# A change to a kernel

A Trainium2 kernel in Tile for eight cores. Each change is traced through the code before it is run; then its result is given, and at the end why.

## The inputs

From the reference program:

~~~python
D_MODEL = 1024
BATCH = 1
SEQ = 512
DEPTH = 2
MIX_WIDTH = D_MODEL
A_HEADS = 6
A_QK_DIM = 32
A_V_DIM = 2 * A_QK_DIM
A_WIDTH = A_HEADS * A_V_DIM
POOL_WINDOWS = (2, 4, 8, 16)
POOL_GROUP_DIM = 64
POOL_GROUPS = len(POOL_WINDOWS)
POOL_WIDTH = POOL_GROUPS * POOL_GROUP_DIM
C_HEADS = 6
C_KV_GROUPS = 2
C_HEADS_PER_GROUP = C_HEADS // C_KV_GROUPS
C_HEAD_DIM = 64
C_WIDTH = C_HEADS * C_HEAD_DIM
C_KV_WIDTH = C_KV_GROUPS * C_HEAD_DIM
CMP_BLOCK = 32
CMP_STRIDE = 16
SEL_BLOCK = 64
N_SEL = 16
WINDOW = 512
N_BRANCH = 3
FORCED_SCORE = 1.0e4
D_FF = 4 * D_MODEL
ROPE_THETA = 10000.0
LN_EPS = 1e-5
RMS_EPS = 1e-6
ALPHA = (2 * DEPTH) ** 0.25
BETA = (8 * DEPTH) ** -0.25
Q_BLOCK = 128
NSA_Q_BLOCK = 64
N_IN = sum(IN_SPLITS)
kernel_name = "hymba_diffattn_pool_nsa_deepnorm"
_drawn_inputs = setup_float32
def setup_float32(seed: int = 0) -> dict:
    key = jax.random.key(0)
    ks = jax.random.split(key, 22)
    def nrm(k, shape, s):
        return jax.random.normal(k, shape, jnp.float32) * s
    return {
        'x': nrm(ks[0], (BATCH, SEQ, D_MODEL), 1.0),
        'w_in': nrm(ks[1], (DEPTH, D_MODEL, N_IN), D_MODEL ** -0.5),
        'lam_q1': nrm(ks[2], (DEPTH, A_QK_DIM), 0.1),
        'lam_k1': nrm(ks[3], (DEPTH, A_QK_DIM), 0.1),
        'lam_q2': nrm(ks[4], (DEPTH, A_QK_DIM), 0.1),
        'lam_k2': nrm(ks[5], (DEPTH, A_QK_DIM), 0.1),
        'subln_g': 1.0 + nrm(ks[6], (DEPTH, A_V_DIM), 0.02),
        'w_pool': nrm(ks[7], (DEPTH, POOL_GROUPS, POOL_GROUP_DIM, POOL_GROUP_DIM), POOL_GROUP_DIM ** -0.5),
        'pool_scale': 1.0 + nrm(ks[8], (DEPTH, POOL_WIDTH), 0.1),
        'cmp_pe_k': nrm(ks[9], (DEPTH, CMP_BLOCK, C_HEAD_DIM), 0.1),
        'cmp_pe_v': nrm(ks[10], (DEPTH, CMP_BLOCK, C_HEAD_DIM), 0.1),
        'w_cmp_k': nrm(ks[11], (DEPTH, CMP_BLOCK, C_HEAD_DIM, C_HEAD_DIM), (CMP_BLOCK * C_HEAD_DIM) ** -0.5),
        'w_cmp_v': nrm(ks[12], (DEPTH, CMP_BLOCK, C_HEAD_DIM, C_HEAD_DIM), (CMP_BLOCK * C_HEAD_DIM) ** -0.5),
        'w_out': nrm(ks[13], (DEPTH, MIX_WIDTH, D_MODEL), BETA * MIX_WIDTH ** -0.5),
        'ln1_g': 1.0 + nrm(ks[14], (DEPTH, D_MODEL), 0.02),
        'ln1_b': nrm(ks[15], (DEPTH, D_MODEL), 0.02),
        'w_up': nrm(ks[16], (DEPTH, D_MODEL, D_FF), D_MODEL ** -0.5),
        'w_down': nrm(ks[17], (DEPTH, D_FF, D_MODEL), BETA * D_FF ** -0.5),
        'ln2_g': 1.0 + nrm(ks[18], (DEPTH, D_MODEL), 0.02),
        'ln2_b': nrm(ks[19], (DEPTH, D_MODEL), 0.02),
    }
def setup_float32(seed=0):
    import zlib
    import numpy as np
    out = dict(_drawn_inputs(seed))
    spreads = {}
    factors = {'lam_q1': 2.785,
     'lam_k1': 3.65,
     'lam_q2': 4.552,
     'subln_g': 8.0,
     'pool_scale': 2.735,
     'cmp_pe_k': 8.0,
     'cmp_pe_v': 3.469}
    for name, (base, spread) in spreads.items():
        noise = np.random.default_rng([zlib.crc32(name.encode()), seed]).standard_normal(out[name].shape)
        drawn = base * np.exp(spread * noise) if base else spread * noise
        out[name] = __import__('jax').numpy.asarray(drawn.astype(out[name].dtype))
    for name, factor in factors.items():
        out[name] = (out[name] * factor).astype(out[name].dtype)
    return out
def setup_inputs():
    return {k: jnp.asarray(v).astype(jnp.bfloat16) for k, v in setup_float32(0).items()}
~~~

## The kernel

This version passes the check below. Parts that the changes do not touch are left out, as marked.

~~~python
import math
import ml_dtypes
import numpy as np
from concourse import mybir
import concourse.bass as bass
BF = mybir.dt.bfloat16
F32 = mybir.dt.float32
AF = mybir.ActivationFunctionType
OP = mybir.AluOpType
AX = mybir.AxisListType
T = 512
D = 1024
DEPTH = 2
ALPHA = (2 * DEPTH) ** 0.25
LN_EPS = 1e-5
RMS_EPS = 1e-6
NEG = -1e30
BIG = 3.0e38
GROUPS = [list(range(8))]
def input_shard_spec():
    eight = ("core_a", "core_b", "hbm")
    return {
        "w_up": (None, None, eight),
        "w_down": (None, eight, None),
    }
class InOrder:
    def __init__(self, tc, eng):
        self._tc, self._eng = tc, eng
    def __getattr__(self, name):
        fn = getattr(self._eng, name)
        def call(*a, **k):
            ins = fn(*a, **k)
            self._tc.keep_in_program_order(ins)
            return ins
        return call
class Packer:
    def __init__(self):
        self.parts, self.off, self.w = [], {}, 0
    def add(self, name, arr):
        arr = np.asarray(arr, np.float32)
        arr = arr.reshape(arr.shape[0], arr.shape[1], -1) if arr.ndim > 2 else arr
        self.off[name] = (self.w, arr.shape[-1])
        self.parts.append(arr)
        self.w += arr.shape[-1]
    def array(self):
        return np.concatenate(self.parts, axis=-1)
def per_core_tables():
# ... lines 48 to 52 left out
    def tab(dim):
        inv = 1.0 / (10000.0 ** (np.arange(0, dim, 2, dtype=np.float64) / dim))
        ang = tq * inv[None, None, :]
        return np.cos(ang), np.sin(ang)
# ... lines 57 to 66 left out
    def mask(tqq, n):
        tk = (8 * np.arange(n)[None, :] + r).reshape(1, 1, 8 * n)
        return np.where(tk <= tqq, 0.0, NEG)
# ... lines 70 to 78 left out
    pr, pj = p // 16, p % 16
    M = np.zeros((8, 128, 4, 4, 64), np.float32)
# ... lines 81 to 108 left out
def kernel(tc, ins, outs):
    nc = tc.nc
    out = outs[0]
    V, A, G, PE, SP = (InOrder(tc, e) for e in (nc.vector, nc.scalar, nc.gpsimd, nc.tensor, nc.sync))
# ... lines 113 to 120 left out
    with tc.sbuf_pool(name="sb", bufs=1) as sb, tc.sbuf_pool(name="wk", bufs=1) as wk, \
            tc.psum_pool(name="ps", bufs=1) as psp:
        cnt = [0]
        def S(shape, dt=BF, name=None):
            return sb.tile(shape, dt, name=name)
        BUFS = {"hr": 2, "xT": 2, "zb": 4, "xh": 2, "hid": 2, "part": 2, "lnt": 2, "lnst": 2, "lnjk": 2, "lnms": 2, "lnnv": 2, "lnrs": 2, "lny": 2,
                "sq": 2, "rst": 2, "Pt": 7, "PTC": 4, "PTA": 4, "Dg": 5, "rq": 4, "sm": 4, "rcp": 4}
        def W(shape, dt=BF, tag="w"):
            cnt[0] += 1
            return wk.tile(shape, dt, name=f"{tag}{cnt[0]}", tag=tag, bufs=BUFS.get(tag, 1))
        def P(nm, tag="S", dt=F32):
            cnt[0] += 1
            return psp.tile([128, 512 if dt == F32 else 1024], dt, name=f"P{nm}_{cnt[0]}", tag=f"b{tag}", bufs={"S": 3, "T": 3, "O": 2}[tag])
        xb = S([128, 512], name="xb")
        xv = ins["x"][0].rearrange("(i r) (n c) -> r n i c", r=8, n=2)
        for n in range(2):
            SP.dma_start(out=xb[64 * n:64 * n + 64, :], in_=xv[bass.ds(pid, 1), n].rearrange("o i c -> (o i) c"))
        ct = S([128, cb.shape[1]], name="ct")
        A.dma_start(out=ct[:], in_=cb_d[:, :])
        wT0 = S([128, 2, 8, 160], name="wT0")
        for h in range(2):
            v = ins["w_in"][0][:, 1280 * h:1280 * h + 1280].rearrange("(k p) (s c) -> s p k c", p=128, s=8)
            SP.dma_start(out=wT0[:, h], in_=v[bass.ds(pid, 1)].rearrange("o p k c -> (o p) k c"))
        wg = S([128, 2, 8, 18], name="wg")
        for l in range(DEPTH):
            A.dma_start(out=wg[:, l], in_=ins["w_in"][l].rearrange("(k p) c -> p k c", p=128)[:, :, 2560:2578])
        lnv = S([4, 4, 2, 256], name="lnv")
        for k, nm in enumerate(("ln1_g", "ln1_b", "ln2_g", "ln2_b")):
            A.dma_start(out=lnv[:, k], in_=ins[nm][:, :].rearrange("l (n c) -> n l c", n=4))
        pct = S([128, pcb.shape[2]], name="pct")
        def C(name):
            o, w = co[name]
            return ct[:, o:o + w]
        def PC(name):
            o, w = pco[name]
            return pct[:, o:o + w]
        ident = C("ident")
        lamt = S([128, 4, 2, 32], name="lamt")
        prow = S([16, 64], name="prow")
# ... lines 160 to 167 left out
        def small_loads():
            gated(pct[0:1, 0:1], pct[:], pc_d[bass.ds(pid, 1)].rearrange("o p f -> (o p) f"), xT[0:1, 0, 0:1])
            for kv, (pn, wn) in enumerate((("cmp_pe_k", "w_cmp_k"), ("cmp_pe_v", "w_cmp_v"))):
                wsrc = ins[wn][:, :, :, :].rearrange("l (a c) d e -> c d (l a) e", c=8)
                psrc = ins[pn][:, :, :].rearrange("l (a c) d -> c (l a) d", c=8)
                SP.dma_start(out=wc[0:64, kv].rearrange("p l a e -> p (l a) e"), in_=wsrc[bass.ds(pid, 1)].rearrange("o d a e -> (o d) a e"))
                SP.dma_start(out=prow[8 * kv:8 * kv + 8, :], in_=psrc[bass.ds(pid, 1)].rearrange("o a d -> (o a) d"))
            for kv in range(2):
                G.tensor_copy(wc[64:128, kv].rearrange("p l a e -> p (l a e)"), wc[0:64, kv].rearrange("p l a e -> p (l a e)"))
        def param_loads():
            SP.dma_start(out=qrow[0:2, 0:64], in_=ins["subln_g"][:, :])
            SP.dma_start(out=qrow[2:6, :], in_=ins["pool_scale"][:, :].rearrange("l (a p) -> (l a) p", p=128))
            for k, nm in enumerate(("lam_q1", "lam_k1", "lam_q2", "lam_k2")):
                SP.dma_start(out=lamt[:, k].rearrange("p a b -> p (a b)"), in_=ins[nm][:, :].flatten().partition_broadcast(128))
        def more_loads():
            for l in range(DEPTH):
                for gp in range(2):
                    SP.dma_start(out=wpool[64 * gp:64 * gp + 64, l], in_=ins["w_pool"][l].rearrange("(a g) c d -> g c a d", g=2)[gp])
            SP.dma_start(out=pairM[:], in_=pair_d[:, :])
            SP.dma_start(out=invc[:].rearrange("p a b -> p (a b)"), in_=inv_d[bass.ds(pid, 1)].rearrange("o p f -> (o p) f"))
        wout = [S([128, 8, 1024], name="wout")] * 2
        wup = [S([128, 8, 512], name="wup")] * 2
        wdn = [S([128, 4, 1024], name="wdn")] * 2
        lnp = S([128, 2, 4, 256], name="lnp")
        xr0 = S([128, 2, 256], name="xr0")
        w1 = {nm: S([128, 2, 8, n], name=f"win{nm}") for nm, n in (("a", 512), ("b", 384), ("c", 384))}
        def gated(cell, o_ap, i_ap, gate):
            G.tensor_copy(cell, gate)
            SP.dma_start(out=o_ap, in_=i_ap)
        def load_wout(l, gate, part=None):
            w = ins["w_out"][l]
            for k0, k1 in (((0, 2),), ((2, 5),), ((0, 2), (2, 5)))[2 if part is None else part]:
                gated(wout[l][0:1, k0, 0:1], wout[l][:, k0:k1, :], w[128 * k0:128 * k1, :].rearrange("(k p) c -> p k c", p=128), gate)
            for g in range(0 if part == 0 else 2):
                r0 = 640 + 192 * g
                gated(wout[l][64 * g:64 * g + 1, 5, 0:1], wout[l][64 * g:64 * g + 64, 5:8, :], w[r0:r0 + 192, :].rearrange("(j e) c -> e j c", e=64), gate)
        def load_ffn(l, gate, which=("up", "down")):
            for kk in range(2 if "up" in which else 0):
                gated(wup[l][0:1, 4 * kk, 0:1], wup[l][:, 4 * kk:4 * kk + 4], ins["w_up"][l].rearrange("(k p) c -> p k c", p=128)[:, 4 * kk:4 * kk + 4], gate)
            for kk in range(2 if "down" in which else 0):
                gated(wdn[l][0:1, 2 * kk, 0:1], wdn[l][:, 2 * kk:2 * kk + 2], ins["w_down"][l].rearrange("(k p) c -> p k c", p=128)[:, 2 * kk:2 * kk + 2], gate)
        def load_win1(nm, gate, hs=(0, 1)):
            src = ins["w_in"][1].rearrange("(k p) c -> p k c", p=128)
            pieces = {"a": ((0, 0, 384, 896), (1, 0, 2048, 2560)), "b": ((0, 0, 0, 384), (1, 0, 1408, 1792)),
                      "c": ((0, 0, 896, 1280), (1, 0, 1280, 1408), (1, 128, 1792, 2048))}[nm]
            for h, o, a, b in pieces:
                if h not in hs:
                    continue
                gated(w1[nm][0:1, h, 0, o:o + 1], w1[nm][:, h, :, o:o + b - a], src[:, :, a:b], gate)
        VS = [S([128, 512], name=f"VS{l}") for l in range(DEPTH)]
        t1k = S([128, 384], name="t1k")
        t2k = S([128, 384], name="t2k")
        qC = S([128, 3, 2, 2, 32], name="qC")
        kcp = S([128, 2, 32], F32, name="kcp")
        epsl = S([128, 2], F32, name="epsl")
        V.memset(epsl[:, 0:1], LN_EPS)
        V.memset(epsl[:, 1:2], RMS_EPS)
        G.memset(t1k[64:128, 256:384], 0.0)
        G.memset(t2k[64:128, 256:384], 0.0)
        G.memset(qC[:], 0.0)
        G.memset(kcp[:], 0.0)
        PJ = S([128, 8, 160], name="PJ")
        KT = S([128, 8, 5, 64], name="KT")
        VL = S([128, 4, 512], name="VL")
        VH = S([128, 4, 384], name="VH")
        KC = S([128, 8, 64], F32, name="KC")
        XA = S([128, 8, 8, 64], name="XA")
        XF = [S([128, 8, 8, 32], name=f"XF{H}") for H in range(2)]
        RC = [S([128, 2, 1024], name=f"RC{H}") for H in range(2)]
        FIN = [t[:].rearrange("p r k i -> p r (k i)") for t in XF]
        shared = [t[:] for t in (PJ, KT, VL, VH, KC, XA, *XF, *RC)]
        def transpose_x(zb, dst):
            pt = P("pt", "T", BF)
            for j in range(4):
                PE.transpose(pt[:, 128 * j:128 * j + 128], zb[:, 128 * j:128 * j + 128], ident)
            V.tensor_copy(dst[:].rearrange("p (n j) i -> p j n i", n=2), pt[:, 0:512].rearrange("p (j n i) -> p j n i", j=4, n=2))
        def keep_warm(n, src, tag="T"):
            wb = P("wb", tag)
            for _ in range(n):
                PE.matmul(wb[:], lhsT=src[:, 0:128], rhs=src, start=True, stop=True)
        def flat(t):
            return t[:].rearrange("p k i -> p (k i)")
        xT = W([128, 8, 64], tag="xT")
        transpose_x(xb, xT)
        def rope_mul(src, lo, hd, cos, sin, t1, t2, e1, e2):
            b, n = src.shape[1], src.shape[2]
            h2 = hd // 2
            def v4(ap, h):
                return ap.rearrange("p b (h e) -> p b h e", e=h)
# ... lines 257 to 262 left out
        class Norm:
            def __init__(self, acc, res, l, which):
                self.acc, self.res = acc, res
                self.g, self.b = lnp[:, l, 2 * which, :], lnp[:, l, 2 * which + 1, :]
            def s0(self):
                self.t = W([128, 256], F32, tag="lnt")
                self.st = W([128, 2], F32, tag="lnst")
                V.scalar_tensor_tensor(self.t[:], self.res, ALPHA, self.acc, OP.mult, OP.add, accum_out=self.st[:, 0:1])
                jk = W([128, 256], BF, tag="lnjk")
                A.activation(jk[:], self.t[:], AF.Square, accum_out=self.st[:, 1:2])
            def s1(self):
                self.pm = P("pm", "T")
                PE.matmul(self.pm[:, 0:2], lhsT=pairM[:], rhs=self.st[:], start=True, stop=True)
            def s2(self):
                self.ms = W([128, 1], F32, tag="lnms")
                V.tensor_copy(self.ms[:], self.pm[:, 0:1])
                nv = W([128, 1], F32, tag="lnnv")
                V.scalar_tensor_tensor(nv[:], self.ms[:], self.ms[:], self.pm[:, 1:2], OP.mult, OP.subtract)
                self.rs = W([128, 1], F32, tag="lnrs")
                A.activation(self.rs[:], nv[:], AF.Ln, scale=-1.0, bias=epsl[:, 0:1])
                A.activation(self.rs[:], self.rs[:], AF.Exp, scale=-0.5)
            def s3(self):
                self.y = W([128, 256], BF, tag="lny")
                V.scalar_tensor_tensor(self.y[:], self.t[:], self.ms[:], self.g, OP.subtract, OP.mult)
            def s4(self):
                self.zb = W([128, 256], BF, tag="zb")
                V.scalar_tensor_tensor(self.zb[:], self.y[:], self.rs[:], self.b, OP.mult, OP.add)
                return self.zb[:]
            def s5(self, dst):
                pt = P("pt", "T", BF)
                for j in range(2):
                    PE.transpose(pt[:, 128 * j:128 * j + 128], self.zb[:, 128 * j:128 * j + 128], ident)
                V.tensor_copy(dst.rearrange("p (n j) i -> p j n i", n=4), pt[:, 0:256].rearrange("p (j n i) -> p j n i", j=2, n=4))
        with tc.collective(replica_groups=GROUPS, shared_outs=shared, sems=32) as cc:
            sem = iter(cc.sems)
            def send(*parts):
                s = next(sem)
                inc, dsts = 0, []
                for dst, src, pat in parts:
                    inc += cc.remote_dma_broadcast_einops(dst, src, remote_sem=s, **pat)
                    dsts.append(dst)
                cc.wait_inc(s, inc, acquire=dsts)
            def gather_x():
                for n in range(2):
                    send((XA[:, :, 4 * n:4 * n + 4, :], xT[:, 4 * n:4 * n + 4, :], dict(repeat="R p k i -> S p R k i")))
            gather_x()
            prx = P("prx", "T")
            for H in range(2):
                for n in range(4):
                    o = 64 * (n // 2) + 32 * H
                    PE.matmul(prx[32 * n:32 * n + 32, 256 * H:256 * H + 256], lhsT=ident[:, o:o + 32], rhs=xb[:, 256 * (n % 2):256 * (n % 2) + 256],
                              start=(H == 0), stop=(H == 1))
            A.copy(xr0[:].rearrange("p h c -> p (h c)"), prx[:])
            for k in range(4):
                pl = P("pl", "T")
                PE.matmul(pl[:], lhsT=C("selN")[0:4, :], rhs=lnv[:, k].rearrange("n l c -> n (l c)"), start=True, stop=True)
                (A.copy if k % 2 else V.tensor_copy)(lnp[:, :, k, :], pl[:].rearrange("p (l c) -> p l c", l=2))
            keep_warm(3, flat(xT))
            small_loads()
            param_loads()
            load_wout(0, xT[0:1, 0, 0:1], 0)
            more_loads()
            def gate_matmul(l):
                pg = P("pg", "T")
                for k in range(8):
                    for h in range(2):
                        for g in range(2):
                            o = 32 * (2 * h + g)
                            PE.matmul(pg[o:o + 32, 0:9], lhsT=xT[:, k, 32 * h:32 * h + 32], rhs=wg[:, l, k, 9 * g:9 * g + 9], start=(k == 0), stop=(k == 7))
                return pg
            def gate_exp(pg):
                ge = W([128, 9], F32, tag="ge")
                V.tensor_scalar(ge[:], pg[:, 0:9], -1.0, 80.0, OP.mult, OP.min)
                A.activation(ge[:], ge[:], AF.Exp)
                return ge
            def gate_rec(ge):
                V.tensor_scalar(ge[:], ge[:], 1.0, None, OP.add)
                gates = W([128, 3, 3], F32, tag="gates")
                V.reciprocal(gates[:].rearrange("p j r -> p (j r)"), ge[:])
                V.tensor_tensor(gates[:, :, 0], gates[:, :, 0], PC("okr").to_broadcast([128, 3]), OP.mult)
                gb = W([128, 3, 3], tag="gateb")
                V.tensor_copy(gb[:].rearrange("p j r -> p (j r)"), gates[:].rearrange("p j r -> p (j r)"))
                pgc = P("pgc", "T")
                for br in range(2):
                    for h in range(2):
                        PE.matmul(pgc[64 * br:64 * br + 64, 3 * h:3 * h + 3], lhsT=ident[:, 64 * h:64 * h + 64], rhs=gb[:, :, 1 + br], start=(h == 0), stop=(h == 1))
                gateC = W([128, 2, 3], F32, tag="gateC")
                V.tensor_copy(gateC[:].rearrange("p h j -> p (h j)"), pgc[:, 0:6])
                return gates, gateC
            pjs = W([128, 8, 160], tag="pjs")
            pjb = [P("pj") for _ in range(3)]
            for n in range(2):
                for r in range(8):
                    b, o = r // 3, 160 * (r % 3)
                    for k in range(4 * n, 4 * n + 4):
                        for h in range(2):
                            PE.matmul(pjb[b][64 * h:64 * h + 64, o:o + 160], lhsT=XA[:, r, k, :], rhs=wT0[:, h, k, :],
                                      start=(r % 3 == 0 and k == 0), stop=(r in (2, 5, 7) and k == 7))
                    if n == 1 and r in (2, 5, 7):
                        dst = pjs[:, 3 * b:r + 1, :].rearrange("p r c -> p (r c)")
                        (A.copy if b != 1 else V.tensor_copy)(dst, pjb[b][:, 0:160 * (r % 3 + 1)])
            send((PJ[:], pjs[:], dict(rearrange="R p S f -> S p R f")))
            gates = gate_rec(gate_exp(gate_matmul(0)))
            ptp = P("ptp", "T", BF)
            PE.transpose(ptp[0:64, 0:16], prow[:], ident[0:16, 0:16])
            prT = S([128, 16], name="prT")
            for h in range(2):
                V.tensor_copy(prT[64 * h:64 * h + 64, :], ptp[0:64, 0:16])
            pec = S([128, 4], F32, name="pec")
            pk0 = P("pk0", "T")
            for g in range(2):
                r = slice(64 * g, 64 * g + 64)
                for c4 in range(4):
# ... lines 376 to 384 left out
            def lambda_2():
                V.tensor_reduce(lams[:], lamp[:], AX.X, OP.add)
                A.activation(lame[:].rearrange("p a b -> p (a b)"), lams[:].rearrange("p a b -> p (a b)"), AF.Exp)
            def lambda_3():
# ... lines 389 to 394 left out
            def lambda_4():
                for l in range(DEPTH):
                    li = 0.8 - 0.6 * math.exp(-0.3 * l)
                    for h in range(2):
                        V.tensor_scalar(gcol[64 * h:64 * h + 64, l:l + 1], ptq2[0:64, l:l + 1], 1.0 - li, None, OP.mult)
                V.tensor_copy(pscol[:].rearrange("p l a -> p (l a)"), ptq2[:, 2:6])
# ... lines 401 to 405 left out
            for l in range(DEPTH):
                def keys(ka, ksw):
                    rope_mul(ka, 0, 32, PC("cosk"), PC("sink"), t1k[0:64, 0:384].unsqueeze(1), t2k[0:64, 0:384].unsqueeze(1), V, V)
                    rope_mul(ksw, 64, 64, PC("cosk"), PC("sink"), t1k[64:128, 0:256].rearrange("p (a e) -> p a e", a=2),
                             t2k[64:128, 0:256].rearrange("p (a e) -> p a e", a=2), V, V)
# ... lines 411 to 421 left out
                def queries(qa, qc):
                    rope_mul(qa, 0, 32, PC("cosq"), PC("sinq"), t1q[0:64, :].unsqueeze(1), t2q[0:64, :].unsqueeze(1), V, V)
                    rope_mul(qc.unsqueeze(1), 64, 64, PC("cosq"), PC("sinq"), t1q[64:128, :].unsqueeze(1), t2q[64:128, :].unsqueeze(1), G, V)
# ... lines 425 to 435 left out
                def queries_c(q4):
                    for g in range(2):
                        r = slice(64 * g, 64 * g + 64)
                        A.copy(qC[r, :, :, g, :], q4[r, :, 1, :].rearrange("p t (h q) -> p t h q", h=2))
                def compressed(kcm, vcm):
                    c1 = W([128, 128], tag="c1")
                    c2 = W([128, 128], tag="c2")
                    rope_mul(kcm.unsqueeze(1), 64, 64, PC("cosk"), PC("sink"), c1[64:128, :].unsqueeze(1), c2[64:128, :].unsqueeze(1), G, V)
                    return c1, c2, vcm
# ... lines 445 to 463 left out
                def compressed_m(pkc):
                    for kv in range(2):
                        V.tensor_scalar(kcp[:, kv, 0:31], pkc[:, 32 * kv:32 * kv + 31], pec[:, 2 * kv + l:2 * kv + l + 1], None, OP.add)
                    send((KC[:], kcp[:].rearrange("p a b -> p (a b)"), dict(repeat="R p f -> S p R f")))
# ... lines 468 to 484 left out
                else:
                    def proj(nm, ks, ps):
                        n = w1[nm].shape[3]
                        for k in ks:
# ... lines 489 to 518 left out
                if l == 0:
                    lambda_3()
                    queries_c(q4)
                    pkc = compressed_mm(kvT)
                def early_0():
                    if l == 1:
                        loc["ge"] = gate_exp(pg)
                    scale_masks()
                    compressed_m(pkc)
                def early_2():
                    if l == 1:
                        loc["gates"] = gate_rec(loc["ge"])
                        queries_c(q4)
                    load_wout(l, kcp[0:1, 0, 0:1], 1 if l == 0 else None)
                    load_ffn(l, kcp[0:1, 0, 0:1], ("up",))
# ... lines 534 to 537 left out
                OFF = (0, 128, 256, 384)
                def gt():
                    return gates if l == 0 else loc["gates"]
                def scale_masks():
                    G.tensor_scalar(eyeL[:], C("eyeA"), lamc[:, l:l + 1], 1.0, OP.mult, OP.mult)
                def stage_s(i):
                    kind, x, H = tiles[i]
                    ps = P("s")
                    nk = (32, 64)[H]
                    sv = ps[:, 0:8 * nk]
                    if kind == "A":
                        PE.matmul(sv, lhsT=qA[:, x, H].rearrange("p u q -> p (u q)"), rhs=KT[:, :, 2 * x, 0:nk], start=True, stop=True)
                    else:
                        for br in range(2):
                            PE.matmul(sv[64 * br:64 * br + 64, :], lhsT=qC[:, x, H].rearrange("p g q -> p (g q)"), rhs=KT[:, :, 1 + 2 * br, 0:nk], start=True, stop=True)
                    st[i] = (sv, nk, PC(("mLo", "mHi")[H]))
# ... lines 554 to 561 left out
                def stage_d(i):
                    kind, x, H = tiles[i]
                    Pt, sm = st[i]
                    rg = W([128, 1], F32, tag="rcp")
                    V.reciprocal(rg[:], sm[:])
                    Dg = W([128, 128], tag="Dg")
                    if kind == "A":
                        G.tensor_scalar(Dg[:, 0:64], eyeL[:], rg[:], 1.0, OP.mult, OP.mult)
                    else:
                        (V if i >= 10 else G).tensor_scalar(Dg[:], ident, rg[:], gt()[1][:, H, x:x + 1], OP.mult, OP.mult)
                    st[i] = (Pt, Dg)
                def stage_t(i):
                    kind, x, H = tiles[i]
                    Pt, Dg = st[i]
                    pt = P("t", "T")
                    nkt = 2 + 2 * H
                    if kind == "A":
                        n = 64 * nkt
                        for kt in range(nkt):
                            PE.matmul(pt[:, 64 * kt:64 * kt + 64], lhsT=Pt[:, kt].rearrange("p r a -> p (r a)"), rhs=Dg[:, 0:64], start=(kt == 0), stop=(kt == nkt - 1))
                        dst = W([128, 256], tag="PTA")
                    else:
                        n = 128 * nkt - 64
                        d3 = Dg[:].rearrange("p (u q) -> p u q", u=4)
                        for kt in range(nkt):
                            rhs, w = (d3[:, :, 16:32], 64) if kt == nkt - 1 else (d3, 128)
                            PE.matmul(pt[:, OFF[kt]:OFF[kt] + w].rearrange("p (u q) -> p u q", u=4), lhsT=Pt[:, kt].rearrange("p r a -> p (r a)"), rhs=rhs,
                                      start=(kt == 0), stop=(kt == nkt - 1))
                        dst = W([128, 448], tag="PTC")
                    (A.copy if i in (4, 6, 8, 9, 11) else V.tensor_copy)(dst[:, 0:n], pt[:, 0:n])
                    st[i] = dst
                def stage_pv(i):
                    kind, x, H = tiles[i]
                    dst = st[i]
                    nkt = 2 + 2 * H
                    for kt in range(nkt):
                        lo = 16 if kt == nkt - 1 else 0
                        w = 32 - lo
                        if kind == "A":
                            for h in range(2):
                                PE.matmul(oH[H][64 * h:64 * h + 64, 32 * x + lo:32 * x + 32], lhsT=VL[:, kt, 64 * (2 * x + h):64 * (2 * x + h) + 64],
                                          rhs=dst[:, 64 * kt + 32 * h + lo:64 * kt + 32 * h + 32], start=(x == 0 and kt == 0), stop=(x == 2 and kt == nkt - 1))
                        else:
                            for br in range(2):
                                for g in range(2):
                                    u = 2 * br + g
                                    PE.matmul(oH[H][64 * g:64 * g + 64, 96 + 32 * x + lo:96 + 32 * x + 32], lhsT=VH[:, kt, 128 * br + 64 * g:128 * br + 64 * g + 64],
                                              rhs=dst[:, OFF[kt] + w * u:OFF[kt] + w * u + w], start=(x == 0 and kt == 0 and br == 0), stop=False)
                mixT = W([128, 2, 8, 32], tag="mixT")
                kcs = W([128, 64], tag="kcs")
                sx = W([128, 3, 32], F32, tag="sx")
                vcT = W([32, 128], tag="vcT")
# ... lines 614 to 618 left out
                yT = W([128, 2, 64], tag="yT")
                bk = {}
                def rms_1(H):
                    sq = bk["sq", H] = W([128, 96], tag="sq")
                    A.activation(sq[:], oH[H][:, 0:96], AF.Square)
                def rms_2(H):
                    bk["ms", H] = P("pms", "T")
                    PE.matmul(bk["ms", H][:, 0:96], lhsT=C("bones"), rhs=bk["sq", H][:], start=True, stop=True)
                def rms_2b(H):
                    rst = bk["rst", H] = W([128, 96], F32, tag="rst")
                    A.activation(rst[:], bk["ms", H][:, 0:96], AF.Ln, bias=epsl[:, 1:2])
                    A.activation(rst[:], rst[:], AF.Exp, scale=-0.5)
                def rms_3(H):
                    V.scalar_tensor_tensor(mixT[:, H, 0:3, :].rearrange("p a q -> p (a q)"), oH[H][:, 0:96], gcol[:, l:l + 1], bk["rst", H][:], OP.mult, OP.mult)
                def mix_c(H):
                    V.tensor_copy(mixT[:, H, 5:8, :].rearrange("p a q -> p (a q)"), oH[H][:, 96:192])
                k1 = W([128, 4, 64], F32, tag="k1")
                k2 = W([128, 2, 64], F32, tag="k2")
                def cmp_0a():
                    G.tensor_tensor(k1[:], KC[:, 0:4], KC[:, 4:8], OP.add)
                def cmp_0b():
                    G.tensor_tensor(k2[:], k1[:, 0:2], k1[:, 2:4], OP.add)
                    G.tensor_tensor(kcs[:], k2[:, 0], k2[:, 1], OP.add)
                def cmp_1():
                    bk["sc"], bk["vc"] = P("psc", "T"), P("pvc", "T")
                    for j in range(3):
                        PE.matmul(bk["sc"][:, 32 * j:32 * j + 32], lhsT=qC[:, j].rearrange("p h g q -> p (h g q)"), rhs=kcs[:, 0:32], start=(j == 0), stop=(j == 2))
                    PE.matmul(bk["vc"][0:32, 0:128], lhsT=kcs[:, 32:64], rhs=ident, start=True, stop=True)
                def cmp_2():
                    V.tensor_tensor(sx[:], bk["sc"][:, 0:96].rearrange("p (j n) -> p j n", j=3), PC("mCmp").unsqueeze(1).to_broadcast([128, 3, 32]), OP.add)
                    V.tensor_reduce(ncm[:], sx[:], AX.X, OP.max, negate=True)
                    A.copy(vcT[:], bk["vc"][0:32, 0:128])
                def cmp_3():
                    G.tensor_tensor(sx[:], sx[:], ncm[:].unsqueeze(2).to_broadcast([128, 3, 32]), OP.add)
                def cmp_4():
                    A.activation(pce[:].rearrange("p j n -> p (j n)"), sx[:].rearrange("p j n -> p (j n)"), AF.Exp)
                def cmp_5():
                    V.tensor_reduce(cs[:], pce[:], AX.X, OP.add)
                    V.reciprocal(cs[:], cs[:])
                    G.tensor_tensor(cs[:], cs[:], gt()[0][:, :, 0], OP.mult)
                    G.tensor_tensor(pcw[:], pce[:], cs[:].unsqueeze(2).to_broadcast([128, 3, 32]), OP.mult)
                def cmp_6():
                    bk["tw"] = P("ptw", "T")
                    for j in range(3):
                        PE.matmul(bk["tw"][0:32, 128 * j:128 * j + 128], lhsT=pcw[:, j, :], rhs=ident, start=(j == 0), stop=(j == 2))
                def cmp_7():
                    V.tensor_copy(pwT[:].rearrange("p j h g q -> p (j h g q)"), bk["tw"][0:32, 0:384])
                def cmp_8(H):
                    for g in range(2):
                        PE.matmul(oH[H][64 * g:64 * g + 64, 96:192], lhsT=vcT[:, 64 * g:64 * g + 64], rhs=pwT[:, :, H, g, :], start=False, stop=True)
                def pool_1():
                    bk["py"] = py = P("py", "T")
                    for gp in range(2):
                        for pr, (Vx, off) in enumerate(((VL, 384), (VH, 256))):
                            g = 2 * pr + gp
                            for kt in range(4):
                                PE.matmul(py[64 * gp:64 * gp + 64, 64 * pr:64 * pr + 64], lhsT=Vx[:, kt, off + 64 * gp:off + 64 * gp + 64],
                                          rhs=PC("M").rearrange("p (k g q) -> p k g q", k=4, g=4)[:, kt, g, :], start=(pr == 0 and kt == 0), stop=(pr == 1 and kt == 3))
                def pool_2():
                    V.tensor_tensor(yT[:], bk["py"][:, 0:128].rearrange("p (a q) -> p a q", a=2), invc[:], OP.mult)
                def pool_3():
                    bk["pb"] = pb = P("pb", "T")
                    for gp in range(2):
                        for pr in range(2):
                            r = slice(64 * gp, 64 * gp + 64)
                            PE.matmul(pb[r, 64 * pr:64 * pr + 64], lhsT=wpool[r, l, pr, :], rhs=yT[r, pr, :], start=(pr == 0), stop=(pr == 1))
                def pool_4():
                    for pr in range(2):
                        A.activation(mixT[:, :, 3 + pr, :], bk["pb"][:, 64 * pr:64 * pr + 64].rearrange("p (h q) -> p h q", h=2), AF.Copy, scale=pscol[:, l, pr:pr + 1])
                po = {}
                def out_proj(H, ks):
                    if H not in po:
                        po[H] = P("po")
                    for k in ks:
                        for n in range(4):
                            PE.matmul(po[H][32 * n:32 * n + 32, 0:256], lhsT=mixT[:, H, k, :], rhs=wout[l][:, k, 256 * n:256 * n + 256], start=(k == 3), stop=(k == 2))
                qf = qA[:].rearrange("p t h u q -> p (t h u q)")
                def spare(H, n):
                    for _ in range(n):
                        PE.matmul(oH[H][:, 192:448], lhsT=qf[:, 0:128], rhs=qf[:, 0:256], start=False, stop=False)
                def lo_ln():
                    nonlocal_na.append(Norm(po[0][:, 0:256], xres[0], l, 0))
                    nonlocal_na[0].s0()
                nonlocal_na = []
                extra = {0: (early_0,), 2: (early_2,), 4: (pool_1,), 5: (cmp_0a,), 6: (cmp_0b, pool_2, cmp_1), 7: (cmp_2, cmp_3, pool_3), 8: (cmp_4, pool_4, cmp_5),
                         9: (lambda: rms_1(0), cmp_6, lambda: rms_2(0), cmp_7, lambda: rms_2b(0)),
                         10: (lambda: cmp_8(0), lambda: mix_c(0), lambda: rms_3(0), lambda: out_proj(0, (3, 4, 5, 6, 7, 0, 1, 2))), 11: (lo_ln,)}
                T_AT = {4: (0,), 5: (1,), 6: (2,), 7: (3, 4), 8: (5,), 9: (6,), 10: (7,), 11: (8,)}
                PV_AT = {6: (0,), 7: (1, 2), 8: (3, 4), 9: (5,), 10: (6,), 11: (7,)}
                stage_s(0)
                if l == 1:
                    pkc = compressed_mm(kvT)
                for i in range(12):
                    if i + 1 < 12:
                        stage_s(i + 1)
                    stage_e(i)
                    if i >= 2:
                        stage_d(i - 2)
                    for k in T_AT.get(i, ()):
                        stage_t(k)
                    if i == 7:
                        spare(0, 1)
                    for k in PV_AT.get(i, ()):
                        stage_pv(k)
                    if i < 4:
                        keep_warm(1, ct[:, 0:512])
                    if i == 8:
                        spare(0, 1)
                    for fn in extra.get(i, ()):
                        fn()
                na = nonlocal_na[0]
                stage_d(10)
                stage_t(9)
                na.s1()
                stage_pv(8)
                rms_1(1)
                stage_d(11)
                stage_t(10)
                na.s2()
                rms_2(1)
                stage_pv(9)
                stage_t(11)
                na.s3()
                stage_pv(10)
                na.s4()
                rms_2b(1)
                out_proj(1, (3, 4))
                stage_pv(11)
                cmp_8(1)
                xh = [W([128, 8, 32], tag="xh")]
                na.s5(xh[0][:])
                send((XF[0][:], xh[0][:], dict(repeat="R p k i -> S p R k i")))
                mix_c(1)
                rms_3(1)
                out_proj(1, (5, 6, 7, 0, 1, 2))
                load_ffn(l, xh[0][0:1, 0, 0:1], ("down",))
                if l == 0:
                    load_win1("a", xh[0][0:1, 0, 0:1], (0,))
                nb = Norm(po[1][:, 0:256], xres[1], l, 0)
                nb.s0()
                nb.s1()
                nb.s2()
                nb.s3()
                nb.s4()
                hid = [W([128, 4, 256], tag="hid") for _ in range(2)]
                parts = [W([128, 2, 1024], tag="part") for _ in range(2)]
                ub = {}
                def r3(ap):
                    return ap.rearrange("p (r t a) -> p r t a", t=2, r=8)
                def up(H, f):
                    if f % 2 == 0:
                        ub[H, f // 2] = P("up")
                    u = ub[H, f // 2][:, 256 * (f % 2):256 * (f % 2) + 256]
                    for k in range(8):
                        PE.matmul(u, lhsT=wup[l][:, k, 128 * f:128 * f + 128], rhs=XF[H][:, :, k, :], start=(k == 0), stop=(k == 7))
                    return u
                def act(H, f, u):
                    hr = W([128, 256], F32, tag="hr")
                    A.activation(hr[:], u, AF.Relu)
                    V.tensor_tensor(hid[H][:, f, :].rearrange("p (t r a) -> p r t a", t=2, r=8), r3(hr[:]), r3(u), OP.mult)
                rpat = dict(rearrange="R (S a) t c -> S (R a) t c")
                def down(H, t, tag):
                    d = [P("dn", tag), P("dn", tag)]
                    for f in range(4):
                        for n in range(2):
                            PE.matmul(d[n][:], lhsT=hid[H][:, f, 128 * t:128 * t + 128], rhs=wdn[l][:, f, 512 * n:512 * n + 512], start=(f == 0), stop=(f == 3))
                    for n in range(2):
                        (V.tensor_copy if n == 0 else A.copy)(parts[H][:, t, 512 * n:512 * n + 512], d[n][:])
                    send((RC[H][:, t:t + 1], parts[H][:, t:t + 1], rpat))
                sel = C("sel").rearrange("p (t i) -> p t i", t=2)
                def reduce(H):
                    pr_ = P("pr")
                    for t in range(2):
                        for n in range(4):
                            PE.matmul(pr_[32 * n:32 * n + 32, 0:256], lhsT=sel[:, t, :], rhs=RC[H][:, t, 256 * n:256 * n + 256], start=(t == 0), stop=(t == 1))
                    return pr_[:, 0:256]
                us = [up(0, f) for f in range(2)]
                xh.append(W([128, 8, 32], tag="xh"))
                nb.s5(xh[1][:])
                send((XF[1][:], xh[1][:], dict(repeat="R p k i -> S p R k i")))
                if l == 0:
                    load_win1("a", xh[1][0:1, 0, 0:1], (1,))
                for f in range(2):
                    act(0, f, us[f])
                for f in range(2, 4):
                    act(0, f, up(0, f))
                down(0, 0, "O")
                down(0, 1, "T")
                if l == 0:
                    load_win1("b", parts[0][0:1, 1, 512:513])
                for f in range(4):
                    act(1, f, up(1, f))
                n2 = [Norm(reduce(0), na.zb[:], l, 1)]
                n2[0].s0()
                down(1, 0, "O")
                n2[0].s1()
                n2[0].s2()
                n2[0].s3()
                z = n2[0].s4()
                last = l + 1 == DEPTH
                if last:
                    send((FIN[0], z, dict(repeat="R p f -> S p R f")))
                else:
                    xT = W([128, 8, 64], tag="xT")
                down(1, 1, "S")
                if not last:
                    n2[0].s5(xT[:, :, 0:32])
                    load_win1("c", parts[1][0:1, 1, 512:513])
                n2.append(Norm(reduce(1), nb.zb[:], l, 1))
                n2[1].s0()
                n2[1].s1()
                n2[1].s2()
                n2[1].s3()
                z = n2[1].s4()
                if last:
                    send((FIN[1], z, dict(repeat="R p f -> S p R f")))
                else:
                    n2[1].s5(xT[:, :, 32:64])
                    xres = [n2[0].zb[:], n2[1].zb[:]]
        ov = out[0].rearrange("(h i r) (n c) -> n h i r c", h=2, r=8, n=4)
        for H in range(2):
            for n in range(4):
                (SP.dma_start if n % 2 == 0 else nc.scalar.dma_start)(out=ov[n, H], in_=FIN[H][32 * n:32 * n + 32])
~~~

## The check

Each version is built for the chip and then run in the instruction-level simulator with its race detector on. The run must end, and the outputs must be finite and agree with the reference within bounds. A version can fail by a data race, a semaphore race, a deadlock, NaN or inf, wrong values, a read of memory that it has not written, or a refusal by the build. The simulator fills memory that was never written with NaN and refuses most reads of bytes that still belong to an earlier tile. Tile gives a tile its slot at its first write; tiles of one tag take their slots in the order in which the code first writes them, while other ready work may be reordered; a deadlock over slots is found when the kernel is built.

## Change 1, to the kernel above

~~~diff
--- before.py
+++ after.py
@@ -141,12 +141,12 @@
         for h in range(2):
             v = ins["w_in"][0][:, 1280 * h:1280 * h + 1280].rearrange("(k p) (s c) -> s p k c", p=128, s=8)
             SP.dma_start(out=wT0[:, h], in_=v[bass.ds(pid, 1)].rearrange("o p k c -> (o p) k c"))
+        lnv = S([4, 4, 2, 256], name="lnv")
+        for k, nm in enumerate(("ln1_g", "ln1_b", "ln2_g", "ln2_b")):
+            SP.dma_start(out=lnv[:, k], in_=ins[nm][:, :].rearrange("l (n c) -> n l c", n=4))
         wg = S([128, 2, 8, 18], name="wg")
         for l in range(DEPTH):
             A.dma_start(out=wg[:, l], in_=ins["w_in"][l].rearrange("(k p) c -> p k c", p=128)[:, :, 2560:2578])
-        lnv = S([4, 4, 2, 256], name="lnv")
-        for k, nm in enumerate(("ln1_g", "ln1_b", "ln2_g", "ln2_b")):
-            A.dma_start(out=lnv[:, k], in_=ins[nm][:, :].rearrange("l (n c) -> n l c", n=4))
         pct = S([128, pcb.shape[2]], name="pct")
         def C(name):
             o, w = co[name]
@@ -218,7 +218,7 @@
         t1k = S([128, 384], name="t1k")
         t2k = S([128, 384], name="t2k")
         qC = S([128, 3, 2, 2, 32], name="qC")
-        kcp = S([128, 2, 32], F32, name="kcp")
+        kcp = S([128, 2, 32], BF, name="kcp")
         epsl = S([128, 2], F32, name="epsl")
         V.memset(epsl[:, 0:1], LN_EPS)
         V.memset(epsl[:, 1:2], RMS_EPS)
@@ -230,7 +230,7 @@
         KT = S([128, 8, 5, 64], name="KT")
         VL = S([128, 4, 512], name="VL")
         VH = S([128, 4, 384], name="VH")
-        KC = S([128, 8, 64], F32, name="KC")
+        KC = S([128, 8, 64], BF, name="KC")
         XA = S([128, 8, 8, 64], name="XA")
         XF = [S([128, 8, 8, 32], name=f"XF{H}") for H in range(2)]
         RC = [S([128, 2, 1024], name=f"RC{H}") for H in range(2)]
@@ -313,11 +313,7 @@
                     PE.matmul(prx[32 * n:32 * n + 32, 256 * H:256 * H + 256], lhsT=ident[:, o:o + 32], rhs=xb[:, 256 * (n % 2):256 * (n % 2) + 256],
                               start=(H == 0), stop=(H == 1))
             A.copy(xr0[:].rearrange("p h c -> p (h c)"), prx[:])
-            for k in range(4):
-                pl = P("pl", "T")
-                PE.matmul(pl[:], lhsT=C("selN")[0:4, :], rhs=lnv[:, k].rearrange("n l c -> n (l c)"), start=True, stop=True)
-                (A.copy if k % 2 else V.tensor_copy)(lnp[:, :, k, :], pl[:].rearrange("p (l c) -> p l c", l=2))
-            keep_warm(3, flat(xT))
+            keep_warm(7, flat(xT))
             small_loads()
             param_loads()
             load_wout(0, xT[0:1, 0, 0:1], 0)
@@ -363,6 +359,10 @@
                         (A.copy if b != 1 else V.tensor_copy)(dst, pjb[b][:, 0:160 * (r % 3 + 1)])
             send((PJ[:], pjs[:], dict(rearrange="R p S f -> S p R f")))
             gates = gate_rec(gate_exp(gate_matmul(0)))
+            for k in range(4):
+                pl = P("pl", "T")
+                PE.matmul(pl[:], lhsT=C("selN")[0:4, :], rhs=lnv[:, k].rearrange("n l c -> n (l c)"), start=True, stop=True)
+                (V.tensor_copy if k == 3 else A.copy)(lnp[:, :, k, :], pl[:].rearrange("p (l c) -> p l c", l=2))
             ptp = P("ptp", "T", BF)
             PE.transpose(ptp[0:64, 0:16], prow[:], ident[0:16, 0:16])
             prT = S([128, 16], name="prT")
@@ -632,13 +632,11 @@
                     V.scalar_tensor_tensor(mixT[:, H, 0:3, :].rearrange("p a q -> p (a q)"), oH[H][:, 0:96], gcol[:, l:l + 1], bk["rst", H][:], OP.mult, OP.mult)
                 def mix_c(H):
                     V.tensor_copy(mixT[:, H, 5:8, :].rearrange("p a q -> p (a q)"), oH[H][:, 96:192])
-                k1 = W([128, 4, 64], F32, tag="k1")
-                k2 = W([128, 2, 64], F32, tag="k2")
-                def cmp_0a():
-                    G.tensor_tensor(k1[:], KC[:, 0:4], KC[:, 4:8], OP.add)
-                def cmp_0b():
-                    G.tensor_tensor(k2[:], k1[:, 0:2], k1[:, 2:4], OP.add)
-                    G.tensor_tensor(kcs[:], k2[:, 0], k2[:, 1], OP.add)
+                def cmp_s():
+                    bk["ks"] = P("pks", "T")
+                    for r in range(8):
+                        PE.matmul(bk["ks"][:, 0:64], lhsT=ident, rhs=KC[:, r, :], start=(r == 0), stop=(r == 7))
+                    A.copy(kcs[:], bk["ks"][:, 0:64])
                 def cmp_1():
                     bk["sc"], bk["vc"] = P("psc", "T"), P("pvc", "T")
                     for j in range(3):
@@ -693,16 +691,13 @@
                         for n in range(4):
                             PE.matmul(po[H][32 * n:32 * n + 32, 0:256], lhsT=mixT[:, H, k, :], rhs=wout[l][:, k, 256 * n:256 * n + 256], start=(k == 3), stop=(k == 2))
                 qf = qA[:].rearrange("p t h u q -> p (t h u q)")
-                def spare(H, n):
+                def spare(n, **flags):
+                    H = 1 if flags["start"] else 0
                     for _ in range(n):
-                        PE.matmul(oH[H][:, 192:448], lhsT=qf[:, 0:128], rhs=qf[:, 0:256], start=False, stop=False)
-                def lo_ln():
-                    nonlocal_na.append(Norm(po[0][:, 0:256], xres[0], l, 0))
-                    nonlocal_na[0].s0()
-                nonlocal_na = []
-                extra = {0: (early_0,), 2: (early_2,), 4: (pool_1,), 5: (cmp_0a,), 6: (cmp_0b, pool_2, cmp_1), 7: (cmp_2, cmp_3, pool_3), 8: (cmp_4, pool_4, cmp_5),
-                         9: (lambda: rms_1(0), cmp_6, lambda: rms_2(0), cmp_7, lambda: rms_2b(0)),
-                         10: (lambda: cmp_8(0), lambda: mix_c(0), lambda: rms_3(0), lambda: out_proj(0, (3, 4, 5, 6, 7, 0, 1, 2))), 11: (lo_ln,)}
+                        PE.matmul(oH[H][:, 192:448], lhsT=qf[:, 0:128], rhs=qf[:, 0:256], **flags)
+                extra = {0: (early_0,), 2: (early_2,), 5: (cmp_s, pool_1), 6: (cmp_1, pool_2), 7: (cmp_2, cmp_3, pool_3), 8: (cmp_4, pool_4, lambda: rms_1(0)),
+                         9: (cmp_5, lambda: rms_2(0), lambda: rms_2b(0)), 10: (cmp_6, lambda: rms_3(0)),
+                         11: (cmp_7, lambda: out_proj(0, (3, 4, 0, 1, 2)), lambda: cmp_8(0), lambda: mix_c(0))}
                 T_AT = {4: (0,), 5: (1,), 6: (2,), 7: (3, 4), 8: (5,), 9: (6,), 10: (7,), 11: (8,)}
                 PV_AT = {6: (0,), 7: (1, 2), 8: (3, 4), 9: (5,), 10: (6,), 11: (7,)}
                 stage_s(0)
@@ -716,59 +711,61 @@
                         stage_d(i - 2)
                     for k in T_AT.get(i, ()):
                         stage_t(k)
-                    if i == 7:
-                        spare(0, 1)
                     for k in PV_AT.get(i, ()):
                         stage_pv(k)
                     if i < 4:
                         keep_warm(1, ct[:, 0:512])
-                    if i == 8:
-                        spare(0, 1)
+                    elif i < 10:
+                        spare(1, start=True, stop=True)
+                    elif i == 10:
+                        spare(2, start=False, stop=False)
                     for fn in extra.get(i, ()):
                         fn()
-                na = nonlocal_na[0]
                 stage_d(10)
                 stage_t(9)
-                na.s1()
+                rms_1(1)
                 stage_pv(8)
-                rms_1(1)
+                out_proj(0, (5, 6, 7))
                 stage_d(11)
                 stage_t(10)
-                na.s2()
+                na = Norm(po[0][:, 0:256], xres[0], l, 0)
+                na.s0()
                 rms_2(1)
+                rms_2b(1)
                 stage_pv(9)
                 stage_t(11)
+                na.s1()
+                stage_pv(10)
+                out_proj(1, (3, 4))
+                na.s2()
+                rms_3(1)
                 na.s3()
-                stage_pv(10)
-                na.s4()
-                rms_2b(1)
-                out_proj(1, (3, 4))
                 stage_pv(11)
                 cmp_8(1)
+                out_proj(1, (0, 1, 2))
+                mix_c(1)
+                na.s4()
+                out_proj(1, (5, 6, 7))
                 xh = [W([128, 8, 32], tag="xh")]
                 na.s5(xh[0][:])
                 send((XF[0][:], xh[0][:], dict(repeat="R p k i -> S p R k i")))
-                mix_c(1)
-                rms_3(1)
-                out_proj(1, (5, 6, 7, 0, 1, 2))
                 load_ffn(l, xh[0][0:1, 0, 0:1], ("down",))
                 if l == 0:
                     load_win1("a", xh[0][0:1, 0, 0:1], (0,))
                 nb = Norm(po[1][:, 0:256], xres[1], l, 0)
                 nb.s0()
+                keep_warm(3, mixT[:].rearrange("p h k q -> p (h k q)"))
                 nb.s1()
+                keep_warm(2, mixT[:].rearrange("p h k q -> p (h k q)"))
                 nb.s2()
                 nb.s3()
                 nb.s4()
                 hid = [W([128, 4, 256], tag="hid") for _ in range(2)]
                 parts = [W([128, 2, 1024], tag="part") for _ in range(2)]
-                ub = {}
                 def r3(ap):
                     return ap.rearrange("p (r t a) -> p r t a", t=2, r=8)
                 def up(H, f):
-                    if f % 2 == 0:
-                        ub[H, f // 2] = P("up")
-                    u = ub[H, f // 2][:, 256 * (f % 2):256 * (f % 2) + 256]
+                    u = P("up", "S" if f < 3 else "O")[:, 0:256]
                     for k in range(8):
                         PE.matmul(u, lhsT=wup[l][:, k, 128 * f:128 * f + 128], rhs=XF[H][:, :, k, :], start=(k == 0), stop=(k == 7))
                     return u
@@ -777,8 +774,8 @@
                     A.activation(hr[:], u, AF.Relu)
                     V.tensor_tensor(hid[H][:, f, :].rearrange("p (t r a) -> p r t a", t=2, r=8), r3(hr[:]), r3(u), OP.mult)
                 rpat = dict(rearrange="R (S a) t c -> S (R a) t c")
-                def down(H, t, tag):
-                    d = [P("dn", tag), P("dn", tag)]
+                def down(H, t, tags):
+                    d = [P("dn", tag) for tag in tags]
                     for f in range(4):
                         for n in range(2):
                             PE.matmul(d[n][:], lhsT=hid[H][:, f, 128 * t:128 * t + 128], rhs=wdn[l][:, f, 512 * n:512 * n + 512], start=(f == 0), stop=(f == 3))
@@ -787,7 +784,7 @@
                     send((RC[H][:, t:t + 1], parts[H][:, t:t + 1], rpat))
                 sel = C("sel").rearrange("p (t i) -> p t i", t=2)
                 def reduce(H):
-                    pr_ = P("pr")
+                    pr_ = P("pr", "O")
                     for t in range(2):
                         for n in range(4):
                             PE.matmul(pr_[32 * n:32 * n + 32, 0:256], lhsT=sel[:, t, :], rhs=RC[H][:, t, 256 * n:256 * n + 256], start=(t == 0), stop=(t == 1))
@@ -798,19 +795,18 @@
                 send((XF[1][:], xh[1][:], dict(repeat="R p k i -> S p R k i")))
                 if l == 0:
                     load_win1("a", xh[1][0:1, 0, 0:1], (1,))
-                for f in range(2):
+                us += [up(0, f) for f in range(2, 4)]
+                for f in range(4):
                     act(0, f, us[f])
-                for f in range(2, 4):
-                    act(0, f, up(0, f))
-                down(0, 0, "O")
-                down(0, 1, "T")
+                down(0, 0, "TT")
+                down(0, 1, "OT")
                 if l == 0:
                     load_win1("b", parts[0][0:1, 1, 512:513])
                 for f in range(4):
                     act(1, f, up(1, f))
                 n2 = [Norm(reduce(0), na.zb[:], l, 1)]
                 n2[0].s0()
-                down(1, 0, "O")
+                down(1, 0, "TT")
                 n2[0].s1()
                 n2[0].s2()
                 n2[0].s3()
@@ -820,13 +816,17 @@
                     send((FIN[0], z, dict(repeat="R p f -> S p R f")))
                 else:
                     xT = W([128, 8, 64], tag="xT")
-                down(1, 1, "S")
+                down(1, 1, "SS")
                 if not last:
                     n2[0].s5(xT[:, :, 0:32])
                     load_win1("c", parts[1][0:1, 1, 512:513])
                 n2.append(Norm(reduce(1), nb.zb[:], l, 1))
                 n2[1].s0()
+                if not last:
+                    keep_warm(2, RC[1][:, 1, 0:512])
                 n2[1].s1()
+                if not last:
+                    keep_warm(6, RC[1][:, 1, 0:512])
                 n2[1].s2()
                 n2[1].s3()
                 z = n2[1].s4()
~~~

### Trace

1. The hunks, in the diff's order.
 - `lnv` moves above `wg`; its four loads go from the `A` queue to `SP`.
 - `kcp` and `KC` change from F32 to BF, same shapes; `KC` is a shared buffer.
 - The four `pl` matmuls that fill `lnp` move behind the layer-0 gates; `keep_warm(3)` becomes `keep_warm(7)`.
 - `cmp_0a`/`cmp_0b` with `k1`, `k2` become `cmp_s`, an identity-matmul sum in a T bank.
 - `spare` now picks `oH[1]` with `start=True`, else `oH[0]`; `extra` is rescheduled and `lo_ln` is dropped.
 - The tail after the tile loop is reordered: `rms_1(1)`, `out_proj`, `Norm` steps.
 - `up` takes one bank per f (tags S, S, S, O); `down` takes a tag string; `reduce` takes O; `keep_warm` calls are added.

2. `lnv`: do its bytes arrive before the matmul? The tile is written by `SP.dma_start(out=lnv[:, k], ...)` and read under the same name by `rhs=lnv[:, k]`. Tile orders read after write across engines. `lnp` is first read in `Norm.s3`, well after the moved loop. The copies go PSUM to SBUF on Activation or Vector, both legal. Closed.

3. `kcp` and `KC` in BF. `compressed_m` writes `kcp[:, kv, 0:31]` by a Vector `tensor_scalar` from PSUM with an fp32 pointer scalar, into SBUF, so narrow output is legal. Column 31 comes from `G.memset(kcp[:], 0.0)`. The send carries 64 BF elements per partition to `KC[:, R, 0:64]`; both sides have the same dtype and count. The gates `kcp[0:1, 0, 0:1]` only feed one-cell copies. Closed.

4. `cmp_s`: for r=0 `start=True`, r=1..6 neither flag, r=7 `stop=True`, all into columns 0:64 of one bank, operands BF `ident` and BF `KC[:, r, :]`. `A.copy(kcs[:], ...)` writes the [128,64] BF tile that `cmp_1` reads at step 6. `KC` is acquired by `send` in `early_0` at step 0. Eight BF values summed in fp32 lose only input rounding, which the BF `kcs` already carries in size. No fault here.

5. T slots (three). Step 5: `stage_t(1)`'s `pt`, then `pks`, then `py`. Step 6: `stage_t(2)`'s `pt`, then `psc` and `pvc`, while `py` lives until `pool_2`. `psc` and `pvc` need the slots of `pks` and `pt`, whose readers, the `kcs` copy and the PTA/PTC copy, come earlier in program order. Step 7: `psc` and `pvc` are held until `cmp_2`, leaving one slot for tiles 3 and 4 in turn, each freed by its own copy. `ptw` lives from step 10 to `cmp_7` at step 11 beside `stage_t(8)`, so two slots are held. No cycle.

6. `spare`, steps 4 to 9: `oH[1][:, 192:448]` with `start=True`. By the Trainium skill's PSUM page, such a matmul clears the written-bits over the whole 2 KiB bank for the quadrants written. Would that cut off a sum in columns 0:192 of `oH[1]`? That depends on which tiles have H=1, so the order of `tiles` matters. Its definition lies among lines left out and is not altered by the diff, but the passing code constrains it.

7. The order of `tiles`, deduced. The loop has 12 tiles; `kind` is A or C, x runs 0..2 (start at x==0, stop at x==2 for kind A only, columns `32 * x` in 0:96 and 96:192), H is 0 or 1: six per H. In the passing code `rms_1(0)` runs in step 9 and `mix_c(0)` in step 10, when `PV_AT` has issued tiles 0..6. So all six H=0 tiles lie in 0..6, and exactly one H=1 tile can be there. In the passing code `rms_1(1)` comes directly after `stage_pv(8)` and reads `oH[1][:, 0:96]`, which needs three A tiles with H=1 among 0..8. One is that single tile in 0..6; the other two must be 7 and 8. Hence tile 8 is an A tile with H=1.

8. Back to the spare. If the lone early H=1 tile is tile 6, its PV runs in step 10, after the last `start=True` at step 9, and nothing open is cleared. Step 10 uses `start=False` on `oH[0]`, columns 192:448, which nobody reads. Harmless if the lone early H=1 tile is tile 6.

9. `rms_1(0)` moved to step 8, with tiles 0..4 issued. Are the three A tiles of H=0 among them? For plain (A,A,A,C,C,C) or alternating order yes; the left-out line settles it. No finding is taken from this.

10. Now `rms_1(1)` in the tail. New order: `stage_d(10)`, `stage_t(9)`, `rms_1(1)`, `stage_pv(8)`. PV issued by then: step 10 tile 6, step 11 tile 7, nothing further. `rms_1` executes `A.activation(sq[:], oH[H][:, 0:96], AF.Square)` with H=1. Tile 8 alone writes its 32-column block `oH[1][:, 32*x:32*x+32]`, and `stage_pv(8)` now follows the read. Does anything else write those columns? `spare` writes 192:448; C tiles and `cmp_8` write 96:192; the other A tiles write their own x blocks. None does.

11. Could scheduling save it? Dependencies follow program order: the Square precedes `stage_pv(8)`, so Tile adds a write-after-read edge and the read comes first on every schedule. For x=2 the block is columns 64:96. In layer 0 those bytes of `oH[1]`'s O bank have no printed earlier writer, and the present tile has not written them; in layer 1 they could only be leftovers of an earlier O tile. The `start=True` clears bits and leaves data. So a third of the Square's input is unwritten memory, which the simulator holds as NaN or as another tile's bytes.

12. The rest of the tail. `out_proj(0, (5,6,7))` follows `mix_c(0)`, after k=2 carried `stop`; the Trainium skill's PSUM page says `last_mm` has no observable effect on hardware. `out_proj(1, (0,1,2))` follows `rms_3(1)`, and `(5,6,7)` follows `mix_c(1)`. `keep_warm` on `mixT` has 2·8·32 = 512 columns, all written by then.

13. FFN banks: `us` takes S, S, S, O; `po[1]` was last read in `nb.s0`. `oH` readers end with `mix_c(1)` before the first O `up`. `down` with "TT", "OT", "SS" frees its banks through its own copies. `reduce` in O follows. No cycle found.

14. Weighing: step 10 yields a certain fault, met in the first layer on every schedule. The Square reads PSUM columns that this tile has not written. The forecast is a refused or NaN-yielding read of unwritten memory, seen at the read itself; NaN spreading to the output through `sq`, `rst` and `mixT` is the next candidate, finite wrong values the third.

Verdict before the run: it reads memory that it has not written, or goes out of bounds (chance of passing: 4 in 100).

### Result

The version read memory that it had not written, or went out of bounds.

~~~text
concourse.bass_interp.WorkerFailure: Worker process crashed during simulation: 1 (exit code 1), 2 (exit code 1), 3 (exit code 1), 4 (exit code 1), 5 (exit code 1), 6 (exit code 1), 7 (exit code 1), 8 (exit code 1)
Worker 1 raised RuntimeError: Attempt to read data for psum tensor PoH_36_553 (id: 21) accessed memory that's partially uninitialized
(The other workers' errors are in this exception's `raised`, and on stderr.)
~~~

## Why change 1 failed

Another version passed the same check. Against the failing version:

~~~diff
--- before.py
+++ after.py
@@ -689,7 +689,7 @@
                         po[H] = P("po")
                     for k in ks:
                         for n in range(4):
-                            PE.matmul(po[H][32 * n:32 * n + 32, 0:256], lhsT=mixT[:, H, k, :], rhs=wout[l][:, k, 256 * n:256 * n + 256], start=(k == 3), stop=(k == 2))
+                            PE.matmul(po[H][32 * n:32 * n + 32, 0:256], lhsT=mixT[:, H, k, :], rhs=wout[l][:, k, 256 * n:256 * n + 256], start=(k == 3), stop=(k == 7))
                 qf = qA[:].rearrange("p t h u q -> p (t h u q)")
                 def spare(n, **flags):
                     H = 1 if flags["start"] else 0
@@ -723,8 +723,8 @@
                         fn()
                 stage_d(10)
                 stage_t(9)
+                stage_pv(8)
                 rms_1(1)
-                stage_pv(8)
                 out_proj(0, (5, 6, 7))
                 stage_d(11)
                 stage_t(10)
~~~

The message names a `PoH` tile, but not the instruction; of the lines in which the passing version differs, only the swap of `rms_1(1)` and `stage_pv(8)` touches such a tile, and it touches `oH[1]`. In the tail the change puts `rms_1(1)` ahead of `stage_pv(8)`. `rms_1` reads all 96 columns with `A.activation(sq[:], oH[H][:, 0:96], AF.Square)`.

At that point `PV_AT` has issued only tiles 0 to 7. The passing kernel's order forces tile 8 to be an A tile with H=1: its `rms_1(0)` and `mix_c(0)` together need all six H=0 tiles within 0..6, and its `rms_1(1)` directly after `stage_pv(8)` needs three A tiles with H=1 within 0..8. So one 32-column block, a third of the input, has no writer yet. No other printed line writes it: `spare` covers 192:448, and `cmp_8` and the C tiles cover 96:192. Since the read comes first in program order, the later write waits for it.

The repair cures this by putting `stage_pv(8)` back before `rms_1(1)`. Its other hunk moves the `stop` flag of `out_proj`, which writes `po` tiles that the message does not name. The deciding rule comes from the message: an unwritten PSUM read is refused. A chip would be harmed as well (not run): the PSUM page says nothing resets its data, so stale values would enter `sq`, then `rst`, and scale that block of `mixT` wrongly.

The trace in hindsight. Steps 7, 10 and 11 decided it: step 7 deduced from the passing kernel's order that tile 8 is an A tile with H=1, and steps 10 and 11 showed the Square reading that tile's block before its only writer. The order of `tiles` stands in left-out lines, so step 9 rested on a guess; the other version, which keeps `rms_1(0)` at step 8 and passes, settles that doubt. It also settles steps 4, 5, 8 and 13, whose lines it shares, for the simulator only. It does not settle step 12's `stop` at k=2, which it moves to k=7. Which block of the three was unwritten stays open: step 11's columns 64:96 were given for x=2 only.

To carry over. When a change swaps a whole-range read of an accumulator with one of the calls that fill it in pieces, list which pieces have been issued by the read's new place; the old order of the passing kernel can tell which piece is last even if the schedule table is not printed.
